# Transformer layer mixing windowed attention, convolution and pooling, then MLP

A Trainium2 kernel in Tile, and a series of changes to it. Each change is traced through the code, then its result is given.

The kernel processes 2048 tokens in four blocks of 512: norm, projections, three mixers and the output projection, and then runs the MLP over two halves of 1024 tokens. Each fp32 operand of the projections is split into a high and a low float32r part, and `mm3` adds three matmuls per chunk in PSUM. The scalar engine makes high parts and exponentials, the vector and GPSIMD engines make low parts and elementwise results, and the sync engine issues most DMAs. Tiles come from tagged rings whose slots are reused only after all readers have finished, and Tile's semaphores order every read after the writes that stand before it in the code. The DMAs that copy parts of `Kd` and `q` across partitions are queued in `late`, as are the stores to `x1s`, and `flush()` issues them.

## The reference

~~~python
import math
import jax, jax.numpy as jnp
from jax import lax
import numpy as np
D_MODEL = 1024
BATCH = 1
SEQ = 2048
DEPTH = 1
HEAD_DIM = 64
ATTN_WIDTH = D_MODEL // 2
CONV_WIDTH = D_MODEL // 4
POOL_WIDTH = D_MODEL // 4
MIX_WIDTH = ATTN_WIDTH + CONV_WIDTH + POOL_WIDTH
N_Q_HEADS = ATTN_WIDTH // HEAD_DIM
N_KV_HEADS = 2
KV_WIDTH = N_KV_HEADS * HEAD_DIM
CONV_K = 3
POOL_WINDOWS = (2, 4, 8, 16)
POOL_GROUP = POOL_WIDTH // len(POOL_WINDOWS)
IN_WIDTH = ATTN_WIDTH + 2 * KV_WIDTH + 3 * CONV_WIDTH + POOL_WIDTH
D_FF = 4 * D_MODEL
WINDOW = 128
BLOCK = 128
N_BUCKETS = 32
MAX_DISTANCE = 128
EPS = 1e-6
NEG = -1e30
kernel_name = "hymba_style_conv_swa_pool_hybrid"
def rmsnorm(x, g):
    xf = x.astype(jnp.float32)
    y = xf * lax.rsqrt(jnp.mean(xf * xf, axis=-1, keepdims=True) + EPS)
    return (y * g.astype(jnp.float32)).astype(x.dtype)
def t5_causal_bucket(dist):
    n = jnp.maximum(dist, 0)
    max_exact = N_BUCKETS // 2
    nf = jnp.maximum(n, 1).astype(jnp.float32)
    large = max_exact + (jnp.log(nf / max_exact) / math.log(MAX_DISTANCE / max_exact)
                         * (N_BUCKETS - max_exact)).astype(jnp.int32)
    large = jnp.minimum(large, N_BUCKETS - 1)
    return jnp.where(n < max_exact, n, large)
def sliding_window_attention(q, k, v, sinks, rel_bias):
    B, S = q.shape[0], q.shape[1]
    nb = S // BLOCK
    G = N_Q_HEADS // N_KV_HEADS
    qb = q.reshape(B, nb, BLOCK, N_KV_HEADS, G, HEAD_DIM)
    kb = k.reshape(B, nb, BLOCK, N_KV_HEADS, HEAD_DIM)
    vb = v.reshape(B, nb, BLOCK, N_KV_HEADS, HEAD_DIM)
    pad = ((0, 0), (1, 0), (0, 0), (0, 0), (0, 0))
    k_band = jnp.concatenate([jnp.pad(kb, pad)[:, :-1], kb], axis=2)
    v_band = jnp.concatenate([jnp.pad(vb, pad)[:, :-1], vb], axis=2)
    scale = 1.0 / math.sqrt(HEAD_DIM)
    scores = jnp.einsum('bnqhgd,bnkhd->bnhgqk', qb, k_band).astype(jnp.float32) * scale
    qi = jnp.arange(BLOCK, dtype=jnp.int32)[:, None] + BLOCK
    kj = jnp.arange(2 * BLOCK, dtype=jnp.int32)[None, :]
    dist = qi - kj
    bias = rel_bias.astype(jnp.float32)[t5_causal_bucket(dist)]
    bias = jnp.transpose(bias, (2, 0, 1)).reshape(N_KV_HEADS, G, BLOCK, 2 * BLOCK)
    band_ok = (dist >= 0) & (dist < WINDOW)
    kpos = jnp.arange(nb, dtype=jnp.int32)[:, None] * BLOCK - BLOCK + kj
    valid = band_ok[None] & (kpos >= 0)[:, None, :]
    scores = jnp.where(valid[None, :, None, None], scores + bias, NEG)
    sink = sinks.astype(jnp.float32).reshape(1, 1, N_KV_HEADS, G, 1, 1)
    m = jnp.maximum(jnp.max(scores, axis=-1, keepdims=True), sink)
    p = jnp.exp(scores - m)
    denom = jnp.sum(p, axis=-1, keepdims=True) + jnp.exp(sink - m)
    probs = (p / denom).astype(v.dtype)
    out = jnp.einsum('bnhgqk,bnkhd->bnqhgd', probs, v_band)
    return out.reshape(B, S, ATTN_WIDTH)
def short_conv_mixer(b_gate, c_gate, hc, conv_w):
    u = c_gate * hc
    y = lax.conv_general_dilated(
        u, conv_w[:, None, :].astype(u.dtype), window_strides=(1,),
        padding=[(CONV_K - 1, 0)], dimension_numbers=('NWC', 'WIO', 'NWC'),
        feature_group_count=CONV_WIDTH)
    return b_gate * y
def multiscale_pool_mixer(p, pool_w, pool_scale):
    B, S = p.shape[0], p.shape[1]
    pf = p.astype(jnp.float32)
    cs = jnp.pad(jnp.cumsum(pf, axis=1), ((0, 0), (1, 0), (0, 0)))
    t = jnp.arange(S, dtype=jnp.int32)
    means = []
    for gi, w in enumerate(POOL_WINDOWS):
        csg = cs[:, :, gi * POOL_GROUP:(gi + 1) * POOL_GROUP]
        upper = csg[:, 1:]
        lower = jnp.pad(csg, ((0, 0), (w - 1, 0), (0, 0)))[:, :S]
        count = jnp.minimum(t + 1, w).astype(jnp.float32)[None, :, None]
        means.append((upper - lower) / count)
    pooled = jnp.concatenate(means, axis=-1) - pf
    pooled = pooled.reshape(B, S, len(POOL_WINDOWS), POOL_GROUP)
    mixed = jnp.einsum('bsgc,gcd->bsgd', pooled, pool_w.astype(jnp.float32)).reshape(B, S, POOL_WIDTH)
    return (mixed * pool_scale.astype(jnp.float32)).astype(p.dtype)
def setup_inputs(seed: int = 0) -> dict:
    key = jax.random.key(seed)
    ks = jax.random.split(key, 14)
    f32 = jnp.float32
    nrm = lambda k, shape, s: jax.random.normal(k, shape, f32) * s
    return {
        "x": nrm(ks[0], (BATCH, SEQ, D_MODEL), 1.0),
        "norm1": 1.0 + nrm(ks[1], (DEPTH, D_MODEL), 0.02),
        "w_in": nrm(ks[2], (DEPTH, D_MODEL, IN_WIDTH), D_MODEL ** -0.5),
        "conv_w": nrm(ks[3], (DEPTH, CONV_K, CONV_WIDTH), CONV_K ** -0.5),
        "sinks": nrm(ks[4], (DEPTH, N_Q_HEADS), 0.5),
        "pool_w": nrm(ks[5], (DEPTH, len(POOL_WINDOWS), POOL_GROUP, POOL_GROUP), POOL_GROUP ** -0.5),
        "pool_scale": 1.0 + nrm(ks[6], (DEPTH, POOL_WIDTH), 0.02),
        "w_out": nrm(ks[7], (DEPTH, MIX_WIDTH, D_MODEL), MIX_WIDTH ** -0.5),
        "norm2": 1.0 + nrm(ks[8], (DEPTH, D_MODEL), 0.02),
        "w1": nrm(ks[9], (DEPTH, D_MODEL, D_FF), D_MODEL ** -0.5),
        "w2": nrm(ks[10], (DEPTH, D_FF, D_MODEL), D_FF ** -0.5),
        "rel_bias": nrm(ks[11], (N_BUCKETS, N_Q_HEADS), 0.2),
        "final_norm": 1.0 + nrm(ks[12], (D_MODEL,), 0.02),
    }
def reference(x, norm1, w_in, conv_w, sinks, pool_w, pool_scale, w_out, norm2, w1, w2, rel_bias, final_norm):
    splits = np.cumsum([ATTN_WIDTH, KV_WIDTH, KV_WIDTH, CONV_WIDTH, CONV_WIDTH, CONV_WIDTH]).tolist()
    for l in range(DEPTH):
        h = rmsnorm(x, norm1[l])
        proj = h @ w_in[l]
        q, k, v, b_gate, c_gate, hc, p = jnp.split(proj, splits, axis=-1)
        attn_out = sliding_window_attention(q, k, v, sinks[l], rel_bias)
        conv_out = short_conv_mixer(b_gate, c_gate, hc, conv_w[l])
        pool_out = multiscale_pool_mixer(p, pool_w[l], pool_scale[l])
        mixed = jnp.concatenate([attn_out, conv_out, pool_out], axis=-1)
        x = x + mixed @ w_out[l]
        h2 = rmsnorm(x, norm2[l])
        x = x + jnp.square(jax.nn.relu(h2 @ w1[l])) @ w2[l]
    return rmsnorm(x, final_norm)
_drawn_inputs = setup_inputs
def setup_inputs(seed=0):
    import zlib
    import numpy as np
    out = dict(_drawn_inputs(seed))
    spreads = {}
    factors = {'norm1': 3.039,
     'sinks': 64.0,
     'pool_scale': 30.387,
     'norm2': 13.27,
     'rel_bias': 3.468,
     'final_norm': 8.313}
    for name, (base, spread) in spreads.items():
        noise = np.random.default_rng([zlib.crc32(name.encode()), seed]).standard_normal(out[name].shape)
        drawn = base * np.exp(spread * noise) if base else spread * noise
        out[name] = __import__('jax').numpy.asarray(drawn.astype(out[name].dtype))
    for name, factor in factors.items():
        out[name] = (out[name] * factor).astype(out[name].dtype)
    return out
~~~

## The kernel

This version passes the check below.

~~~python
import math
from contextlib import ExitStack
import numpy as np
import concourse.bass as bass
import concourse.tile as tile
from concourse import mybir
from concourse._compat import with_exitstack
from concourse.masks import make_identity
F32 = mybir.dt.float32
F32R = mybir.dt.float32r
I32 = mybir.dt.int32
AF = mybir.ActivationFunctionType
ALU = mybir.AluOpType
AX = mybir.AxisListType
PSUM = bass.MemoryType.PSUM
DRAM = bass.MemoryType.DRAM
P = 128
D = 1024
KC = D // P
S = 2048
T = 512
NB = S // T
HD = 64
NH = 8
NKV = 2
DFF = 4096
NBUCKET = 32
MAXDIST = 128
WINDOW = 128
EPS = 1e-6
NEG = -1e30
POOL_WINDOWS = (2, 4, 8, 16)
ELEN = 384
PG1, PG2, PGF = 0, 8, 16
PCW = 24
PPS = 30
PIW = 32
PIC = 34
PSK = PIC + 32
NPAR = PSK + NH
IN_ORDER = (4, 0, 1, 5, 2, 3, 12, 13, 8, 10, 6, 9, 11, 7)
HALF = S // 2
NBK = HALF // T
FCH = 8
FPC = DFF // FCH // P
def f32(ap):
    return ap.bitcast(F32)
@with_exitstack
def tile_trunk(
    ctx: ExitStack,
    tc: tile.TileContext,
    xT: bass.AP,
    win: bass.AP,
    wout: bass.AP,
    w1: bass.AP,
    w2: bass.AP,
    par: bass.AP,
    rel: bass.AP,
    oneh: bass.AP,
    pw: bass.AP,
    outT: bass.AP,
):
    nc = tc.nc
    pe, act, dve, gp, sp = nc.tensor, nc.scalar, nc.vector, nc.gpsimd, nc.sync
    cst = ctx.enter_context(tc.tile_pool(name="cst", bufs=1, side="left"))
    wp = ctx.enter_context(tc.tile_pool(name="wp", bufs=2, side="left"))
    dr = ctx.enter_context(tc.tile_pool(name="dr", bufs=1, space=DRAM))
    def opened(name, **kw):
        st = ExitStack()
        return st.enter_context(tc.tile_pool(name=name, reuse_waits="tile", **kw)), st
    seq = []
    for b in range(NB):
        seq += [win[c] for c in IN_ORDER]
        seq += [wout[c] for c in range(KC)]
    for h in range(2):
        for c in range(FCH):
            seq.append(w1[c * FPC])
            if c:
                seq += [w2[c - 1, i] for i in range(4)]
            seq += [w1[c * FPC + f] for f in range(1, FPC)]
        seq += [w2[FCH - 1, i] for i in range(4)]
    raws, parts = [], []
    SPLIT_LEAD = 2
    pH = None
    def w_load():
        i = len(raws)
        if i < len(seq):
            t = wp.tile([P, D], F32, tag="raw", name=f"wr{i}", bufs=2)
            sp.dma_start(t, seq[i])
            raws.append(t)
    def w_split(eng=gp):
        i = len(parts)
        r = raws[i].rearrange("p (k c) -> p k c", k=KC)
        if i < len(seq) - 1:
            hi = wp.tile([P, KC, P], F32R, tag="whi", name=f"wh{i}", bufs=3)
            lo = wp.tile([P, KC, P], F32R, tag="wlo", name=f"wl{i}", bufs=3)
            act.copy(hi, r)
            eng.tensor_tensor(out=lo, in0=r, in1=f32(hi), op=ALU.subtract)
            parts.append(([hi[:, m] for m in range(KC)], [lo[:, m] for m in range(KC)]))
            return
        his, los = [], []
        for d in range(2):
            hi = pH.tile([P, FPC, P], F32R, tag=f"hh0_{d}", name=f"wh{i}_{d}")
            lo = pH.tile([P, FPC, P], F32R, tag=f"hl0_{d}", name=f"wl{i}_{d}")
            rd = r[:, d * FPC : (d + 1) * FPC]
            act.copy(hi, rd)
            eng.tensor_tensor(out=lo, in0=rd, in1=f32(hi), op=ALU.subtract)
            his += [hi[:, m] for m in range(FPC)]
            los += [lo[:, m] for m in range(FPC)]
        parts.append((his, los))
    used = [0]
    late = []
    def w_next(ahead=SPLIT_LEAD):
        i = used[0]
        used[0] += 1
        while len(parts) <= min(i + ahead, len(seq) - 1):
            while len(raws) <= min(len(parts) + 1, len(seq) - 1):
                w_load()
            w_split()
        flush()
        return parts[i]
    def flush():
        while late:
            late.pop(0)()
    def mm3(ps, hi, lo, xh, xl, first, last):
        pe.matmul(ps, hi, xh, start=first, stop=False)
        pe.matmul(ps, hi, xl, start=False, stop=False)
        pe.matmul(ps, lo, xh, start=False, stop=last)
    prm = cst.tile([P, NPAR], F32, name="prm")
    ident = cst.tile([P, P], F32, name="ident")
    ones = cst.tile([P, 1], F32, name="ones")
    rstd2 = cst.tile([P, S // P], F32, name="rstd2")
    x1s = [[dr.tile([P, T], F32, name=f"x1s_{b}_{k}") for k in range(KC)] for b in range(NB)]
    esc = dr.tile([NH, P, ELEN], F32, name="esc")
    pA, sA = opened("pA", bufs=1, side="right")
    pB, sB = opened("pB", bufs=1, side="left")
    ps_mm, s1 = opened("ps_mm", bufs=3, space=PSUM)
    ps_sc, s2 = opened("ps_sc", bufs=1, space=PSUM)
    ps_tr, s3 = opened("ps_tr", bufs=2, space=PSUM)
    ps_av, s4 = opened("ps_av", bufs=1, space=PSUM)
    def tmp(name):
        return pB.tile([P, T], F32, tag="tmp", name=name, bufs=4)
    def rstd_of(accs, r, psp, tag, name):
        n = accs[0].shape[-1] // P
        ps = psp.tile([P, T], F32, tag=tag, name=f"pst_{name}")
        for j in range(n):
            for m, acc in enumerate(accs):
                pe.matmul(
                    ps[:, j : j + 1], acc[:, j * P : (j + 1) * P], ones, start=(m == 0), stop=(m == len(accs) - 1)
                )
        v = cst.tile([P, 4], F32, tag="nv", name=f"nv_{name}", bufs=2)[:, :n]
        y = cst.tile([P, 4], F32, tag="ny", name=f"ny_{name}", bufs=2)[:, :n]
        t = cst.tile([P, 4], F32, tag="nt", name=f"nt_{name}", bufs=2)[:, :n]
        dve.tensor_scalar(out=v, in0=ps[:, :n], scalar1=EPS, scalar2=None, op0=ALU.add)
        dve.tensor_scalar(
            out=y.bitcast(I32), in0=v.bitcast(I32), scalar1=-0.5, scalar2=1597463007.0,
            op0=ALU.mult, op1=ALU.add,
        )
        dve.tensor_scalar(out=v, in0=v, scalar1=-0.5, scalar2=None, op0=ALU.mult)
        for it in range(3):
            dve.tensor_tensor(out=t, in0=y, in1=y, op=ALU.mult)
            dve.tensor_tensor(out=t, in0=t, in1=v, op=ALU.mult)
            dve.scalar_tensor_tensor(
                out=(r if it == 2 else y), in0=t, scalar=1.5, in1=y, op0=ALU.add, op1=ALU.mult
            )
    def bcast(r, out, psp, tag, name):
        n = r.shape[-1]
        ps = psp.tile([P, T], F32, tag=tag, name=f"pbc_{name}")
        for j in range(n):
            pe.matmul(ps[:, j * P : (j + 1) * P], r[:, j : j + 1].to_broadcast([P, P]), ident, start=True, stop=True)
        if out is None:
            return ps[:, : n * P]
        act.copy(out, ps[:, : n * P])
        return out
    xr, xhl, rbs, nacc = {}, {}, {}, {}
    def norm_load(b, k):
        t = pA.tile([P, T], F32, tag="xr", name=f"xr{b}_{k}", bufs=KC)
        sp.dma_start(t, xT[k * P : (k + 1) * P, b * T : (b + 1) * T])
        xr[b, k] = t
    def norm_square(b, k, eng):
        if k == 0:
            nacc[b] = pB.tile([P, T], F32, tag="acc", name=f"acc{b}")
            act.activation(nacc[b], xr[b, k], AF.Square)
            return
        sq = tmp(f"sq{b}_{k}")
        act.activation(sq, xr[b, k], AF.Square)
        eng.tensor_tensor(out=nacc[b], in0=nacc[b], in1=sq, op=ALU.add)
    nr = {}
    def norm_rstd(b):
        nr[b] = cst.tile([P, 4], F32, tag="nr", name=f"r1_{b}", bufs=2)
        rstd_of([nacc[b]], nr[b], ps_tr, "tr", f"n1_{b}")
    def norm_bcast(b):
        rbs[b] = pB.tile([P, T], F32, tag="rb", name=f"rb{b}")
        bcast(nr[b], rbs[b], ps_tr, "tr", f"n1_{b}")
    def norm_apply(b, k):
        if k == 0:
            xhl[b] = (
                pA.tile([P, KC, T], F32R, tag="xh", name=f"xh{b}"), pA.tile([P, KC, T], F32R, tag="xl", name=f"xl{b}")
            )
        xh, xl = xhl[b]
        g = prm[:, PG1 + k : PG1 + k + 1]
        if b == 0:
            act.activation(xh[:, k], xr[b, k], AF.Copy, scale=g)
            dve.scalar_tensor_tensor(
                out=xl[:, k], in0=xr[b, k], scalar=g, in1=f32(xh[:, k]), op0=ALU.mult, op1=ALU.subtract
            )
            return
        hf = tmp(f"hf{b}_{k}")
        dve.scalar_tensor_tensor(out=hf, in0=xr[b, k], scalar=g, in1=rbs[b], op0=ALU.mult, op1=ALU.mult)
        act.copy(xh[:, k], hf)
        dve.tensor_tensor(out=xl[:, k], in0=hf, in1=f32(xh[:, k]), op=ALU.subtract)
    dve.memset(ones, 1.0 / D)
    warm = cst.tile([P, 1], F32, name="warm")
    act.dma_start(prm, par)
    act.activation(warm, ones, AF.Exp)
    for k in range(KC):
        norm_load(0, k)
        if k in (0, 2, 4):
            w_load()
    make_identity(nc, ident)
    for k in range(KC + 2):
        if k < KC:
            norm_apply(0, k)
        if k in (0, 2, 4):
            w_split(dve)
        if k >= 2:
            norm_square(0, k - 2, gp)
    bias = pA.tile([P, NH, 2 * P], F32, name="bias")
    def build_bias():
        oh = pA.tile([P, ELEN], F32, tag="pth", name="oh", bufs=3)
        rl = pA.tile([P, NH], F32, name="rl")
        gp.memset(oh, 0.0)
        gp.memset(rl, 1.0)
        sp.dma_start(oh[0 : NBUCKET + 1], oneh)
        sp.dma_start(rl[0:NBUCKET], rel)
        ps = ps_tr.tile([P, T], F32, tag="tr", name="pse")
        pe.matmul(ps[:NH, :ELEN], rl, oh, start=True, stop=True)
        e = tmp("e8")
        act.copy(e[:NH, :ELEN], ps[:NH, :ELEN])
        sp.dma_start(esc[:], e[:NH, :ELEN].unsqueeze(1).to_broadcast([NH, P, ELEN]))
        full = esc[:]
        skew = bass.AP(full.tensor, full.offset + P - 1, [[ELEN - 1, P], [P * ELEN, NH], [1, 2 * P]])
        sp.dma_start(bias, skew)
    pwh = cst.tile([P, 2, P], F32R, name="pwh")
    pwl = cst.tile([P, 2, P], F32R, name="pwl")
    pwr = pA.tile([P, 2, P], F32, tag="ptl", name="pwr", bufs=3)
    gp.memset(pwr, 0.0)
    def load_pw():
        for g in range(4):
            o = (g % 2) * 64
            sp.dma_start(pwr[o : o + 64, g // 2, o : o + 64], pw[g])
    def build_pw():
        act.copy(pwh, pwr)
        dve.tensor_tensor(out=pwl, in0=pwr, in1=f32(pwh), op=ALU.subtract)
    Kd = pA.tile([P, 4, P + T], F32R, name="Kd")
    VV = pA.tile([P, 5, NKV, P], F32R, name="VV")
    uu = pB.tile([P, 2, 2 + T], F32, name="uu")
    pp = pB.tile([P, 2, 16 + T], F32, name="pp")
    mxh = pB.tile([P, KC, T], F32R, name="mxh")
    mxl = pB.tile([P, KC, T], F32R, name="mxl")
    gp.memset(uu[:, :, 0:2], 0.0)
    gp.memset(pp[:, :, 0:16], 0.0)
    first = {}
    def start_first(tiles):
        ws = [w_next(0) for _ in tiles]
        xh, xl = xhl[0]
        pss = [ps_mm.tile([P, T], F32, tag="mm", name=f"pj0_{i}") for i in tiles]
        for step in range(KC + 2 * len(tiles) - 2):
            for n, ((hi, lo), ps) in enumerate(zip(ws, pss)):
                k = step - 2 * n
                if 0 <= k < KC:
                    mm3(ps, hi[k], lo[k], xh[:, k], xl[:, k], k == 0, k == KC - 1)
        first.update(zip(tiles, pss))
    def proj(b, i, mid=None, bank=None):
        if b == 0 and i in first:
            ps = first[i]
            flush()
        else:
            hi, lo = w_next()
            xh, xl = xhl[b]
            ps = ps_mm.tile([P, T], F32, tag="mm", name=f"pj{b}_{i}") if bank is None else bank
            for k in range(KC):
                if k == KC // 2 and mid:
                    mid()
                mm3(ps, hi[k], lo[k], xh[:, k], xl[:, k], k == 0, k == KC - 1)
        return ps
    def scaled(b, i, ps):
        if b:
            return ps
        z = pB.tile([P, T], F32, tag="xo", name=f"z{i}", bufs=2)
        dve.tensor_tensor(out=z, in0=ps, in1=rbs[0], op=ALU.mult)
        return z
    def do_k(b, ps):
        if b:
            gp.tensor_copy(Kd[:, :, 0:P], f32(Kd[:, :, T : T + P]))
        for g in range(NKV):
            o = g * 64
            act.copy(Kd[o : o + 64, 2 * g, P:], ps[o : o + 64])
            dve.tensor_tensor(
                out=Kd[o : o + 64, 2 * g + 1, P:], in0=ps[o : o + 64], in1=f32(Kd[o : o + 64, 2 * g, P:]),
                op=ALU.subtract,
            )
            z = 64 - o
            late.append(
                lambda o=o, z=z, g=g: sp.dma_start(
                    f32(Kd[z : z + 64, 2 * g : 2 * g + 2, P:]), f32(Kd[o : o + 64, 2 * g : 2 * g + 2, P:])
                )
            )
    def do_v(b, ps):
        vt = ps
        if b:
            vt = tmp(f"vt{b}")
            act.copy(vt, ps)
            gp.tensor_copy(VV[:, 0], f32(VV[:, 4]))
        pt = ps_tr.tile([P, T], F32, tag="tr", name=f"pvt{b}")
        for j in range(4):
            pe.transpose(pt[:, j * P : (j + 1) * P], vt[:, j * P : (j + 1) * P], ident)
        pt = pt.rearrange("p (j g d) -> p j g d", j=4, g=NKV)
        for g in range(NKV):
            hi, lo = VV[:, 1:5, g, g * HD : (g + 1) * HD], VV[:, 1:5, g, (1 - g) * HD : (2 - g) * HD]
            act.copy(hi, pt[:, :, g])
            dve.tensor_tensor(out=lo, in0=pt[:, :, g], in1=f32(hi), op=ALU.subtract)
    Q = {}
    def do_q(b, i, ps):
        q = pA.tile([P, 2, T], F32R, tag=f"q{i}", name=f"q{b}_{i}")
        ql = tmp(f"ql{b}_{i}")
        for a in range(2):
            o = a * 64
            act.copy(q[o : o + 64, a], ps[o : o + 64])
            dve.tensor_tensor(
                out=ql[o : o + 64].bitcast(F32R), in0=ps[o : o + 64], in1=f32(q[o : o + 64, a]), op=ALU.subtract
            )
            z = 64 - o
            late.append(lambda o=o, z=z, a=a: sp.dma_start(f32(q[z : z + 64, a]), ql[o : o + 64]))
        Q[b, i] = q
    def att_scores(b, j, g):
        k0 = P if (b == 0 and j == 0) else 0
        n = 2 * P - k0
        sc = ps_sc.tile([P, 4, 2 * P], F32, tag="sc", name=f"sc{b}_{j}_{g}")
        for m in range(4):
            q = Q[b, 2 * g + m // 2]
            w = q[:, m % 2, j * P : (j + 1) * P]
            c = j * P + k0
            pe.matmul(sc[:, m, k0:], w, Kd[:, 2 * g, c : c + n], start=True, stop=False)
            pe.matmul(sc[:, m, k0:], w, Kd[:, 2 * g + 1, c : c + n], start=False, stop=True)
        s = pA.tile([P, 4, 2 * P + 1], F32, tag="s", name=f"s{b}_{j}_{g}", bufs=2)
        gp.tensor_copy(s[:, :, 2 * P], prm[:, PSK + 4 * g : PSK + 4 * g + 4])
        dve.scalar_tensor_tensor(
            out=s[:, :, k0 : 2 * P], in0=sc[:, :, k0:], scalar=1.0 / math.sqrt(HD),
            in1=bias[:, 4 * g : 4 * g + 4, k0:], op0=ALU.mult, op1=ALU.add,
        )
        nm = cst.tile([P, 4], F32, tag="nm", name=f"nm{b}_{j}_{g}", bufs=2)
        den = cst.tile([P, 4], F32, tag="den", name=f"den{b}_{j}_{g}", bufs=2)
        rd = cst.tile([P, 4], F32, tag="rd", name=f"rd{b}_{j}_{g}", bufs=2)
        dve.tensor_reduce(out=nm, in_=s[:, :, k0:], op=ALU.max, axis=AX.X, negate=True)
        for m in range(4):
            act.activation(
                s[:, m, k0:], s[:, m, k0:], AF.Exp, bias=nm[:, m : m + 1], accum_out=den[:, m : m + 1]
            )
        dve.reciprocal(out=rd, in_=den)
        dve.tensor_tensor(
            out=s[:, :, k0 : 2 * P], in0=s[:, :, k0 : 2 * P], in1=rd.unsqueeze(2).to_broadcast([P, 4, n]), op=ALU.mult
        )
        return b, j, g, s
    def att_trans(b, j, g, s):
        pts = []
        for kh in range(1 if (b == 0 and j == 0) else 0, 2):
            ps = ps_tr.tile([P, T], F32, tag="tr", name=f"pt{b}_{j}_{g}_{kh}")
            for m in range(4):
                pe.transpose(ps[:, m * P : (m + 1) * P], s[:, m, kh * P : (kh + 1) * P], ident)
            ph = pA.tile([P, T], F32R, tag="pth", name=f"pth{b}_{j}_{g}_{kh}", bufs=3)
            pl = pA.tile([P, T], F32R, tag="ptl", name=f"ptl{b}_{j}_{g}_{kh}", bufs=3)
            act.copy(ph, ps)
            dve.tensor_tensor(out=pl, in0=ps, in1=f32(ph), op=ALU.subtract)
            pts.append((kh, ph, pl))
        return b, j, g, pts
    def att_av(b, j, g, pts):
        av = ps_av.tile([P, T], F32, tag="av", name=f"av{b}_{j}_{g}")
        for n, (kh, ph, pl) in enumerate(pts):
            pe.matmul(av, VV[:, j + kh, g], ph, start=(n == 0), stop=False)
            pe.matmul(av, VV[:, j + kh, g], pl, start=False, stop=(n == len(pts) - 1))
        return b, j, g, av
    def att_out(b, j, g, av, eng):
        rows, other = slice(g * HD, (g + 1) * HD), slice((1 - g) * HD, (2 - g) * HD)
        o = tmp(f"ao{b}_{j}_{g}")[rows]
        act.copy(o, av[other])
        dve.tensor_tensor(out=o, in0=av[rows], in1=o, op=ALU.add)
        o = o.rearrange("p (m q) -> p m q", m=4)
        hi = mxh[rows, 0:4, j * P : (j + 1) * P]
        lo = mxl[rows, 0:4, j * P : (j + 1) * P]
        act.copy(hi, o)
        eng.tensor_tensor(out=lo, in0=o, in1=f32(hi), op=ALU.subtract)
    ct = {}
    def do_C(b, i, ps):
        ct[i] = tmp(f"ct{b}_{i}")
        act.copy(ct[i], ps)
    def do_hc(b, i, ps):
        if b:
            gp.tensor_copy(uu[:, i, 0:2], uu[:, i, T : T + 2])
        (dve if b else gp).tensor_tensor(out=uu[:, i, 2:], in0=ps, in1=ct[i], op=ALU.mult)
        y = pB.tile([P, T], F32, tag="cy", name=f"cy{b}_{i}", bufs=1)
        w = [prm[:, PCW + 3 * i + n : PCW + 3 * i + n + 1] for n in range(3)]
        act.activation(y, uu[:, i, 2 : 2 + T], AF.Copy, scale=w[2])
        for n in (1, 0):
            dve.scalar_tensor_tensor(
                out=y, in0=uu[:, i, n : n + T], scalar=w[n], in1=y, op0=ALU.mult, op1=ALU.add
            )
        ct["y", i] = y
    def do_B(b, i, ps):
        o = tmp(f"bo{b}_{i}")
        dve.tensor_tensor(out=o, in0=ps, in1=ct["y", i], op=ALU.mult)
        act.copy(mxh[:, 4 + i], o)
        gp.tensor_tensor(out=mxl[:, 4 + i], in0=o, in1=f32(mxh[:, 4 + i]), op=ALU.subtract)
    def do_p(b, i, ps):
        if b:
            gp.tensor_copy(pp[:, i, 0:16], pp[:, i, T : T + 16])
        act.copy(pp[:, i, 16:], ps)
        x = pp[:, i]
        def add(o, src, rows, lo, sh, dst0=0):
            gp.tensor_tensor(
                out=o[rows, lo:], in0=src[rows, lo:], in1=src[rows, lo - sh : 16 + T - sh], op=ALU.add
            )
        a = pB.tile([P, 16 + T], F32, tag="ps0", name=f"ps0{b}_{i}", bufs=1)
        c = pB.tile([P, 16 + T], F32, tag="ps1", name=f"ps1{b}_{i}", bufs=1)
        up, dn, al = slice(0, 64), slice(64, 128), slice(0, 128)
        if i == 0:
            add(c, x, up, 16, 1)
            add(a, x, dn, 14, 1)
            add(c, a, dn, 16, 2)
        else:
            add(a, x, al, 2, 1)
            add(c, a, al, 4, 2)
            add(a, c, al, 8, 4)
            add(c, a, dn, 16, 8)
        ct["s", i] = ((up, c), (dn, c)) if i == 0 else ((up, a), (dn, c))
    def do_pool(b, i):
        o = tmp(f"po{b}_{i}")
        x = pp[:, i]
        for rows, c in ct["s", i]:
            dve.scalar_tensor_tensor(
                out=o[rows], in0=c[rows, 16:], scalar=prm[rows, PIW + i : PIW + i + 1], in1=x[rows, 16:],
                op0=ALU.mult, op1=ALU.subtract,
            )
            if b == 0:
                ic = prm[rows, PIC + 16 * i : PIC + 16 * i + 16]
                dve.tensor_tensor(out=o[rows, 0:16], in0=c[rows, 16:32], in1=ic, op=ALU.mult)
                dve.tensor_tensor(out=o[rows, 0:16], in0=o[rows, 0:16], in1=x[rows, 16:32], op=ALU.subtract)
        oh = tmp(f"poh{b}_{i}").bitcast(F32R)
        ol = tmp(f"pol{b}_{i}").bitcast(F32R)
        act.copy(oh, o)
        gp.tensor_tensor(out=ol, in0=o, in1=f32(oh), op=ALU.subtract)
        ct["p", i] = (oh, ol)
    def do_pmix(b, i):
        oh, ol = ct["p", i]
        ps = ps_tr.tile([P, T], F32, tag="tr", name=f"ppm{b}_{i}")
        mm3(ps, pwh[:, i], pwl[:, i], oh, ol, True, True)
        sc = prm[:, PPS + i : PPS + i + 1]
        act.activation(mxh[:, 6 + i], ps, AF.Copy, scale=sc)
        dve.scalar_tensor_tensor(
            out=mxl[:, 6 + i], in0=ps, scalar=sc, in1=f32(mxh[:, 6 + i]), op0=ALU.mult, op1=ALU.subtract
        )
    acc2 = {}
    def out_proj(b, c):
        hi, lo = w_next()
        xo = pB.tile([P, T], F32, tag="xo", name=f"xo{b}_{c}", bufs=2)
        sp.dma_start(xo, xT[c * P : (c + 1) * P, b * T : (b + 1) * T])
        ps = ps_mm.tile([P, T], F32, tag="mm", name=f"po{b}_{c}")
        for n, k in enumerate((6, 7, 4, 5, 0, 1, 2, 3)):
            mm3(ps, hi[k], lo[k], mxh[:, k], mxl[:, k], n == 0, n == KC - 1)
        dve.tensor_tensor(out=xo, in0=ps, in1=xo, op=ALU.add)
        late.append(lambda: sp.dma_start(x1s[b][c], xo))
        if c == 0:
            acc2[b] = cst.tile([P, T], F32, tag="acc2", name=f"acc2_{b}")
            act.activation(acc2[b], xo, AF.Square)
        else:
            sq = tmp(f"sr{b}_{c}")
            act.activation(sq, xo, AF.Square)
            gp.tensor_tensor(out=acc2[b], in0=acc2[b], in1=sq, op=ALU.add)
    rb2 = {}
    def norm2_bcast(h, n, psp, tag):
        b = h * NBK + n
        rb2[b] = pH.tile([P, T], F32, tag="rb", name=f"rb2_{b}", bufs=2)
        bcast(rstd2[:, 4 * b : 4 * b + 4], rb2[b], psp, tag, f"n2_{b}")
    hh, hl = {}, {}
    def norm2_apply(h, k, n):
        b = h * NBK + n
        xx = pH.tile([P, T], F32, tag="xx", name=f"xx{b}_{k}", bufs=3)
        sp.dma_start(xx, x1s[b][k])
        hf = pH.tile([P, T], F32, tag="hf", name=f"hg{b}_{k}", bufs=2)
        dve.scalar_tensor_tensor(
            out=hf, in0=xx, scalar=prm[:, PG2 + k : PG2 + k + 1], in1=rb2[b], op0=ALU.mult, op1=ALU.mult
        )
        a = pH.tile([P, T], F32R, tag=f"hh{k}_{n}", name=f"hh{b}_{k}")
        l = pH.tile([P, T], F32R, tag=f"hl{k}_{n}", name=f"hl{b}_{k}")
        act.copy(a, hf)
        dve.tensor_tensor(out=l, in0=hf, in1=f32(a), op=ALU.subtract)
        hh[h, k, n], hl[h, k, n] = a, l
    units = [(j, g) for g in range(NKV) for j in range(4)]
    evac = {4: do_k, 5: do_v}
    for i in range(4):
        evac[i] = lambda b, ps, i=i: do_q(b, i, ps)
    for i in range(2):
        evac[6 + i] = lambda b, ps, i=i: do_B(b, i, ps)
        evac[8 + i] = lambda b, ps, i=i: do_C(b, i, ps)
        evac[10 + i] = lambda b, ps, i=i: do_hc(b, i, ps)
        evac[12 + i] = lambda b, ps, i=i: do_p(b, i, ps)
    NPRE = 3
    for b in range(NB):
        if b == 0:
            start_first(IN_ORDER[:3])
            load_pw()
            norm_rstd(0)
            build_bias()
            bank = ps_sc.tile([P, 2, T], F32, tag="sc", name="pj0_q")
            first[IN_ORDER[3]] = proj(0, IN_ORDER[3], bank=bank[:, 0])
            norm_bcast(0)
            build_pw()
        for i in IN_ORDER[:NPRE]:
            ps = proj(b, i)
            evac[i](b, scaled(b, i, ps))
        if b:
            rstd_of([acc2[b - 1]], rstd2[:, 4 * b - 4 : 4 * b], ps_tr, "tr", f"n2_{b - 1}")
        st1, st2 = {}, {}
        for n, i in enumerate(IN_ORDER[NPRE:]):
            if n < KC and b + 1 < NB:
                norm_load(b + 1, n)
            def mid(n=n):
                if 2 <= n < 10:
                    st2[n] = att_trans(*st1.pop(n - 2))
            ps = proj(b, i, mid)
            if 2 <= n < 10:
                av = att_av(*st2.pop(n))
            evac[i](b, scaled(b, i, ps))
            if 2 <= n < 10:
                att_out(*av, gp)
            if n < 8:
                st1[n] = att_scores(b, *units[n])
            if n == 5:
                do_pool(b, 0)
            elif n == 7:
                do_pool(b, 1)
                do_pmix(b, 0)
            elif n == 9:
                do_pmix(b, 1)
            if 2 <= n < 6 and b + 1 < NB:
                norm_square(b + 1, n - 2, gp)
        if b + 1 == NB:
            sA.close()
            pH, sH = opened("pH", bufs=1, side="right")
        for c in range(KC):
            if b + 1 < NB:
                if c < 4:
                    norm_square(b + 1, c + 4, gp)
                elif c == 4:
                    norm_rstd(b + 1)
                else:
                    if c == 5:
                        norm_bcast(b + 1)
                    for k in {5: (0, 1), 6: (2, 3, 4), 7: (5, 6, 7)}[c]:
                        norm_apply(b + 1, k)
            else:
                if c == 0:
                    norm2_bcast(0, 0, ps_tr, "tr")
                    norm2_bcast(0, 1, ps_tr, "tr")
                norm2_apply(0, c, 0)
                norm2_apply(0, c, 1)
            out_proj(b, c)
    flush()
    for st in (sB, s4, s3, s2, s1):
        st.close()
    pY, sY = opened("pY", bufs=1, side="left")
    ps1, t1 = opened("ps1", bufs=2, space=PSUM)
    ps2, t2 = opened("ps2", bufs=2, space=PSUM)
    def tm2(name):
        return pY.tile([P, T], F32, tag="tm", name=name, bufs=5)
    hid = {}
    both = range(NBK)
    def mlp1(h, c, f):
        hi, lo = w_next()
        ps = [ps1.tile([P, T], F32, tag=f"a{n}", name=f"m{h}_{c}_{f}_{n}") for n in range(NBK)]
        for k in range(KC):
            for n in range(NBK):
                mm3(ps[n], hi[k], lo[k], hh[h, k, n], hl[h, k, n], k == 0, k == KC - 1)
        th = pY.tile([P, HALF], F32R, tag="th", name=f"th{h}_{c}_{f}", bufs=5)
        tl = pY.tile([P, HALF], F32R, tag="tl", name=f"tl{h}_{c}_{f}", bufs=5)
        for n in range(NBK):
            o = slice(n * T, (n + 1) * T)
            r = tm2(f"r{h}_{c}_{f}_{n}")
            act.activation(r, ps[n], AF.Relu)
            dve.tensor_tensor(out=r, in0=r, in1=r, op=ALU.mult)
            act.copy(th[:, o], r)
            dve.tensor_tensor(out=tl[:, o], in0=r, in1=f32(th[:, o]), op=ALU.subtract)
        hid[c, f] = (th, tl)
    def mlp2(h, c, y, after=lambda k: None):
        for i in range(4):
            hi, lo = w_next()
            for d in range(2):
                k = 2 * i + d
                ps = [ps2.tile([P, T], F32, tag=f"b{n}", name=f"o{h}_{c}_{k}_{n}") for n in both]
                for f in range(FPC):
                    th, tl = hid[c, f]
                    m = d * FPC + f
                    for n in both:
                        o = slice(n * T, (n + 1) * T)
                        mm3(ps[n], hi[m], lo[m], th[:, o], tl[:, o], f == 0, f == FPC - 1)
                for n in both:
                    dve.tensor_tensor(out=y[k, n], in0=ps[n], in1=y[k, n], op=ALU.add)
                after(k)
    def mlp2_last(c, ws, t0, w, y, after):
        n, off, o = t0 // T, t0 % T, slice(t0, t0 + w)
        for k in range(KC):
            hi, lo = ws[k // 2]
            ps = ps2.tile([P, T], F32, tag=f"b{k % 2}", name=f"ol{t0}_{k}")[:, :w]
            for f in range(FPC):
                th, tl = hid[c, f]
                m = k % 2 * FPC + f
                mm3(ps, hi[m], lo[m], th[:, o], tl[:, o], f == 0, f == FPC - 1)
            yk = y[k, n][:, off : off + w]
            dve.tensor_tensor(out=yk, in0=ps, in1=yk, op=ALU.add)
            after(k)
    acc3, r3, rb3 = {}, {}, {}
    def final_square(t0, w, k, y):
        n, o = t0 % HALF // T, t0 % T
        yk = y[k, n][:, o : o + w]
        if k == 0:
            a = pY.tile([P, T], F32, tag="acc", name=f"acc3_{t0}", bufs=2)[:, :w]
            act.activation(a, yk, AF.Square)
            acc3[t0] = [a]
            return
        if t0 < HALF:
            sq = tm2(f"sf{t0}_{k}")[:, :w]
        else:
            sq = pH.tile([P, T], F32, tag=f"{'hl' if t0 // (T // 2) % 2 else 'hh'}{k}_1", name=f"sf{t0}_{k}")[:, :w]
        act.activation(sq, yk, AF.Square)
        if k < KC - 1:
            a = acc3[t0][0]
            gp.tensor_tensor(out=a, in0=a, in1=sq, op=ALU.add)
        else:
            acc3[t0].append(sq)
    def final_rstd(t0, w):
        r3[t0] = cst.tile([P, 4], F32, tag="nr3", name=f"r3_{t0}", bufs=2)[:, : w // P]
        rstd_of(acc3[t0], r3[t0], ps1, "a0", f"n3_{t0}")
    def final_bcast(t0, w, copy=True):
        out = pY.tile([P, T], F32, tag="rb", name=f"rb3_{t0}", bufs=2)[:, :w] if copy else None
        rb3[t0] = bcast(r3[t0], out, ps1, "a1", f"n3_{t0}")
    def final_apply(t0, w, k, y, m=1):
        n, off = t0 % HALF // T, t0 % T
        if t0 < HALF:
            o = tm2(f"of{t0}_{k}")
        else:
            o = pH.tile([P, T], F32, tag=f"{'hl' if t0 // (T // 2) % 2 else 'hh'}{1 + k % 7}_0", name=f"of{t0}_{k}")
        o = o[:, : m * w].rearrange("p (m w) -> p m w", m=m)
        for j in range(m):
            dve.scalar_tensor_tensor(
                out=o[:, j], in0=y[k + j, n][:, off : off + w], scalar=prm[:, PGF + k + j : PGF + k + j + 1],
                in1=rb3[t0], op0=ALU.mult, op1=ALU.mult,
            )
        dst = outT[k * P : (k + m) * P, t0 : t0 + w].rearrange("(m p) w -> p m w", p=P)
        sp.dma_start(dst, o)
    def y_load(h, k, n):
        t = pY.tile([P, T], F32, tag=f"y{k}_{n}", name=f"y{h}_{k}_{n}")
        sp.dma_start(t, x1s[h * NBK + n][k])
        return t
    y0 = {(k, n): y_load(0, k, n) for k in range(KC) for n in both}
    y1 = {}
    for c in range(FCH):
        mlp1(0, c, 0)
        if c:
            mlp2(0, c - 1, y0)
        for f in range(1, FPC):
            mlp1(0, c, f)
            if c == 0 and f == 1:
                b = NB - 1
                rstd_of([acc2[b]], rstd2[:, 4 * b : 4 * b + 4], ps2, "b0", f"n2_{b}")
    for n in both:
        norm2_bcast(1, n, ps2, f"b{n}")
    def between(k):
        for n in both:
            final_square(n * T, T, k, y0)
            norm2_apply(1, k, n)
    mlp2(0, FCH - 1, y0, between)
    todo = [(k, n) for n in both for k in range(KC)]
    for c in range(FCH):
        mlp1(1, c, 0)
        if c == 0:
            for n in both:
                final_rstd(n * T, T)
        else:
            mlp2(1, c - 1, y1)
        for f in range(1, FPC):
            if c == 0:
                if f == 1:
                    for n in both:
                        final_bcast(n * T, T)
                for k, n in todo[(f - 1) * 6 : f * 6]:
                    final_apply(n * T, T, k, y0)
                    y1[k, n] = y_load(1, k, n)
            mlp1(1, c, f)
    ws = [w_next(0) for _ in range(4)]
    groups = [(0, T), (T, T // 2), (T + T // 2, T // 2)]
    for m, (t0, w) in enumerate(groups):
        def after(k, m=m, t0=t0, w=w):
            final_square(HALF + t0, w, k, y1)
            if m == 0:
                return
            p0, pw_ = HALF + groups[m - 1][0], groups[m - 1][1]
            if k == 1:
                final_rstd(p0, pw_)
            elif k == 2:
                final_bcast(p0, pw_)
            elif k > 3 and m == 1:
                for kk in range(2 * k - 8, 2 * k - 6):
                    final_apply(p0, pw_, kk, y1)
            elif k > 4:
                final_apply(p0, pw_, 2 * k - 10, y1, 2)
        mlp2_last(FCH - 1, ws, t0, w, y1, after)
    (p0, pw_), (t0, w) = groups[-2:]
    final_rstd(HALF + t0, w)
    final_apply(HALF + p0, pw_, 6, y1, 2)
    final_bcast(HALF + t0, w, copy=False)
    for k in range(0, KC, 2):
        final_apply(HALF + t0, w, k, y1, 2)
    for st in (t2, t1, sY, sH):
        st.close()
def _one_hot():
    oh = np.zeros((NBUCKET + 1, ELEN), np.float32)
    half = NBUCKET // 2
    for n in range(ELEN):
        dist = 2 * P - 1 - n
        if 0 <= dist < WINDOW:
            d = dist
            if dist >= half:
                d = half + int(math.log(dist / half) / math.log(MAXDIST / half) * (NBUCKET - half))
            oh[min(d, NBUCKET - 1), n] = 1.0
        else:
            oh[NBUCKET, n] = NEG
    return oh
def _params(norm1, norm2, final_norm, conv_w, pool_scale, sinks):
    par = np.zeros((P, NPAR), np.float32)
    for col, g in ((PG1, norm1[0]), (PG2, norm2[0]), (PGF, final_norm)):
        par[:, col : col + KC] = g.reshape(KC, P).T
    par[:, PCW : PCW + 6] = conv_w[0].reshape(3, 2, P).transpose(2, 1, 0).reshape(P, 6)
    par[:, PPS : PPS + 2] = pool_scale[0].reshape(2, P).T
    par[:, PSK : PSK + NH] = sinks[0]
    for i in range(2):
        for a in range(2):
            w = POOL_WINDOWS[2 * i + a]
            rows = slice(64 * a, 64 * a + 64)
            par[rows, PIW + i] = 1.0 / w
            par[rows, PIC + 16 * i : PIC + 16 * i + 16] = 1.0 / np.minimum(np.arange(16) + 1, w)
    return par
def _col_tiles(w):
    r, c = w.shape
    return w.reshape(r // P, P, c // P, P).transpose(2, 1, 0, 3).reshape(c // P, P, r)
_OUT = ("out_0_dram", (D, S), "float32")
def kernel(**inputs):
    import concourse.bacc as _bacc
    from concourse.bass_utils import run_bass_kernel_spmd as _run
    a = {k: np.asarray(v) for k, v in inputs.items()}
    w2 = a["w2"][0].reshape(FCH, FPC, P, 4, 2, P).transpose(0, 3, 2, 4, 1, 5)
    wo = a["w_out"][0]
    wo = np.concatenate([wo[: NH * HD].reshape(NKV, NH // NKV, HD, D).transpose(1, 0, 2, 3).reshape(-1, D), wo[NH * HD :]])
    host = {
        "xT": a["x"][0].T,
        "win": _col_tiles(a["w_in"][0]),
        "wout": _col_tiles(wo),
        "w1": _col_tiles(a["w1"][0]),
        "w2": w2.reshape(FCH, 4, P, D),
        "par": _params(a["norm1"], a["norm2"], a["final_norm"], a["conv_w"], a["pool_scale"], a["sinks"]),
        "rel": a["rel_bias"],
        "oneh": _one_hot(),
        "pw": a["pool_w"][0],
    }
    nc = _bacc.Bacc("TRN2", target_bir_lowering=False, num_devices=1)
    arrays, args = {}, []
    for name, v in host.items():
        v = np.ascontiguousarray(v)
        arrays[f"in_{name}_dram"] = v
        args.append(nc.dram_tensor(f"in_{name}_dram", v.shape, mybir.dt.from_np(v.dtype), kind="ExternalInput").ap())
    args.append(nc.dram_tensor(_OUT[0], _OUT[1], F32, kind="ExternalOutput").ap())
    with tile.TileContext(nc, schedule_with_timeline_sim=True) as tc:
        tile_trunk(tc, *args)
    r = _run(nc, [arrays], core_ids=[0])
    return np.ascontiguousarray(r.results[0][_OUT[0]].T)[None]
~~~

## The check

Each version is built for the chip and then run in the instruction-level simulator with its race detector on. The run must end, and the outputs must be finite and agree with the reference within bounds. A version can fail by a data race (a PSUM bank conflict among them), a semaphore race, a deadlock, NaN or inf, wrong values, a read of memory that it has not written, or a refusal by the build. The simulator fills memory that was never written with NaN and refuses most reads of bytes that still belong to an earlier tile. Tile gives a tile its slot at its first write; tiles of one tag take their slots in the order in which the code first writes them, while other ready work may be reordered; a deadlock over slots is found when the kernel is built.

## Change 1, to the kernel above

~~~diff
--- before.py
+++ after.py
@@ -397,7 +397,7 @@
     def do_hc(b, i, ps):
         if b:
             gp.tensor_copy(uu[:, i, 0:2], uu[:, i, T : T + 2])
-        (dve if b else gp).tensor_tensor(out=uu[:, i, 2:], in0=ps, in1=ct[i], op=ALU.mult)
+        dve.tensor_tensor(out=uu[:, i, 2:], in0=ps, in1=ct[i], op=ALU.mult)
         y = pB.tile([P, T], F32, tag="cy", name=f"cy{b}_{i}", bufs=1)
         w = [prm[:, PCW + 3 * i + n : PCW + 3 * i + n + 1] for n in range(3)]
         act.activation(y, uu[:, i, 2 : 2 + T], AF.Copy, scale=w[2])
@@ -549,14 +549,12 @@
             pH, sH = opened("pH", bufs=1, side="right")
         for c in range(KC):
             if b + 1 < NB:
-                if c < 4:
-                    norm_square(b + 1, c + 4, gp)
-                elif c == 4:
+                if c == 2:
                     norm_rstd(b + 1)
-                else:
-                    if c == 5:
-                        norm_bcast(b + 1)
-                    for k in {5: (0, 1), 6: (2, 3, 4), 7: (5, 6, 7)}[c]:
+                elif c == 3:
+                    norm_bcast(b + 1)
+                if c > 3:
+                    for k in range(2 * c - 8, 2 * c - 6):
                         norm_apply(b + 1, k)
             else:
                 if c == 0:
@@ -610,7 +608,7 @@
         n, off, o = t0 // T, t0 % T, slice(t0, t0 + w)
         for k in range(KC):
             hi, lo = ws[k // 2]
-            ps = ps2.tile([P, T], F32, tag=f"b{k % 2}", name=f"ol{t0}_{k}")[:, :w]
+            ps = ps2.tile([P, T], F32, tag=f"b{n}", name=f"ol{t0}_{k}")[:, :w]
             for f in range(FPC):
                 th, tl = hid[c, f]
                 m = k % 2 * FPC + f
~~~

The change runs the `do_hc` product on the vector engine in every block, removes `norm_square` from the output-projection loop while moving `norm_rstd`, `norm_bcast` and `norm_apply` to other steps, and tags the `mlp2_last` accumulators by `n`. Two things are to be checked: whether each `ps2` slot is evacuated before `mlp2_last` refills it, and whether `nacc[b + 1]` holds all eight squared chunks when `norm_rstd` reads it.

`mlp2_last` runs with `t0` of 0, 512 and 768, so `n` is 0, 1 and 1: eight tiles go to tag `b0`, then sixteen to `b1`. Each tag has two slots. A tile receives `FPC` = 4 `mm3` calls and is then read once, by `dve.tensor_tensor(out=yk, in0=ps, in1=yk, op=ALU.add)`. Tile k + 2 takes the slot that the add of tile k gave back, and that add waits only for tile k's own matmuls and for earlier work on `yk`. The slots are evacuated before they are refilled.

For a later block, `norm_square(b + 1, n - 2, gp)` runs under `if 2 <= n < 6`, which squares chunks 0 to 3. The output-projection loop goes straight to `norm_rstd(b + 1)` at `c == 2`, and no other line squares chunks 4 to 7. `nacc[b + 1]` therefore sums 512 of 1024 features, while `ones` holds 1.0 / D with D = 1024.

The mean square is about half its value and the reciprocal root about 1.41 times too large. `norm_apply` scales all eight chunks by it. Block 0 squares all eight in the prologue, so the tokens from 512 on start from a wrong normalised input.

Verdict: it gives wrong values.

Result: the version gave wrong values.

~~~text
output 0 (1, 2048, 1024): relative error 2.809e-01 (under 2e-2 is asked for); farthest at (0, 858, 959): 1.7226001024246216 for -13.339218139648438
~~~

## Change 2, to the kernel above

~~~diff
--- before.py
+++ after.py
@@ -448,7 +448,7 @@
         oh = tmp(f"poh{b}_{i}").bitcast(F32R)
         ol = tmp(f"pol{b}_{i}").bitcast(F32R)
         act.copy(oh, o)
-        gp.tensor_tensor(out=ol, in0=o, in1=f32(oh), op=ALU.subtract)
+        dve.tensor_tensor(out=ol, in0=o, in1=f32(oh), op=ALU.subtract)
         ct["p", i] = (oh, ol)
     def do_pmix(b, i):
         oh, ol = ct["p", i]
~~~

The change moves the subtraction in `do_pool` that forms the low part `ol` from the GPSIMD engine to the vector engine. Two things are to be checked: whether a `tmp` slot for `ol` can always be freed by work that does not itself wait behind this subtraction, and whether `oh` is completely written by `act.copy` before the subtraction reads it.

The `tmp` ring has four slots. At `n == 5`, `ct[0]` and the `o`, `oh` and `ol` of i = 0 fill them once `ao` of that step is released. At `n == 7`, `oh` and `ol` of i = 0 still hold two, and `o` and `oh` of i = 1 take the others once `bo` and `ao` of that step are released by readers standing earlier in the code. The new `ol` is a fifth tile, and `do_pmix(b, 0)`, which frees the old pair, follows it in the code.

The freeing work is `mm3` on the tensor engine. It reads `pwh`, `pwl` and the finished i = 0 pair, and needs one `tr` slot. The two `tr` tiles of this step's `att_trans` are drained by `act.copy(ph, ps)` and the `pl` subtraction, both ahead of `do_pool(b, 1)`. Nothing on that path waits for the new `ol`, so its slot always arrives.

`act.copy(oh, o)` writes the whole [128, 512] tile, and the subtraction names that same tile as `in1=f32(oh)`. Tile records the read after the write and makes the vector engine wait for the scalar engine's completion. `o`, `oh` and `ol` all lie in SBUF from partition 0, and `do_pmix` reads `ol` after this write.

Verdict: it passes the check.

Result: the version passed the check.

## Change 3, to the kernel above

~~~diff
--- before.py
+++ after.py
@@ -397,7 +397,7 @@
     def do_hc(b, i, ps):
         if b:
             gp.tensor_copy(uu[:, i, 0:2], uu[:, i, T : T + 2])
-        (dve if b else gp).tensor_tensor(out=uu[:, i, 2:], in0=ps, in1=ct[i], op=ALU.mult)
+        dve.tensor_tensor(out=uu[:, i, 2:], in0=ps, in1=ct[i], op=ALU.mult)
         y = pB.tile([P, T], F32, tag="cy", name=f"cy{b}_{i}", bufs=1)
         w = [prm[:, PCW + 3 * i + n : PCW + 3 * i + n + 1] for n in range(3)]
         act.activation(y, uu[:, i, 2 : 2 + T], AF.Copy, scale=w[2])
@@ -410,7 +410,7 @@
         o = tmp(f"bo{b}_{i}")
         dve.tensor_tensor(out=o, in0=ps, in1=ct["y", i], op=ALU.mult)
         act.copy(mxh[:, 4 + i], o)
-        gp.tensor_tensor(out=mxl[:, 4 + i], in0=o, in1=f32(mxh[:, 4 + i]), op=ALU.subtract)
+        dve.tensor_tensor(out=mxl[:, 4 + i], in0=o, in1=f32(mxh[:, 4 + i]), op=ALU.subtract)
     def do_p(b, i, ps):
         if b:
             gp.tensor_copy(pp[:, i, 0:16], pp[:, i, T : T + 16])
~~~

The change issues the gate product in `do_hc` for the first block, and the low-part subtraction in `do_B` for all blocks, on the vector engine instead of GPSIMD. Two things are to be checked: whether `uu[:, i, 2:]` is written before the convolution taps read it, and whether `mxl[:, 4 + i]` is formed from the finished `mxh[:, 4 + i]` before `out_proj` reads it.

In block 0, `scaled` returns `z`, an SBUF tile written by the vector engine, and `ct[i]` comes from `act.copy(ct[i], ps)`. The product reads both and writes columns 2 to 513 of `uu[:, i]`. The taps stand after it: the scalar activation reads columns 2 to 513, and the two vector taps read 1 to 512 and 0 to 511. Columns 0 and 1 come from `gp.memset(uu[:, :, 0:2], 0.0)`. Tile waits on each of these writes, the one on the same engine included, so every tap reads finished data. Later blocks already used `dve` here.

In `do_B` the vector engine makes `o`, `act.copy(mxh[:, 4 + i], o)` writes the high part, and the subtraction reads both. The copy needs nothing from the subtraction, so no circle arises on the vector queue.

`mxl` is one tile reused by every block. The write waits for the previous block's `out_proj` matmuls, which depend on nothing in this block. This block's `out_proj` reads planes 4 and 5 later in the code and waits for the vector engine's write.

Verdict: it passes the check.

Result: the version passed the check.

## Change 4, on top of change 3

This one passes the check and is taken as given; a later change starts from it.

~~~diff
--- before.py
+++ after.py
@@ -410,7 +410,7 @@
         o = tmp(f"bo{b}_{i}")
         dve.tensor_tensor(out=o, in0=ps, in1=ct["y", i], op=ALU.mult)
         act.copy(mxh[:, 4 + i], o)
-        dve.tensor_tensor(out=mxl[:, 4 + i], in0=o, in1=f32(mxh[:, 4 + i]), op=ALU.subtract)
+        gp.tensor_tensor(out=mxl[:, 4 + i], in0=o, in1=f32(mxh[:, 4 + i]), op=ALU.subtract)
     def do_p(b, i, ps):
         if b:
             gp.tensor_copy(pp[:, i, 0:16], pp[:, i, T : T + 16])
~~~

## Change 5, on top of change 4

~~~diff
--- before.py
+++ after.py
@@ -274,7 +274,6 @@
     def proj(b, i, mid=None, bank=None):
         if b == 0 and i in first:
             ps = first[i]
-            flush()
         else:
             hi, lo = w_next()
             xh, xl = xhl[b]
@@ -542,21 +541,19 @@
                 do_pmix(b, 0)
             elif n == 9:
                 do_pmix(b, 1)
-            if 2 <= n < 6 and b + 1 < NB:
+            if 2 <= n < 10 and b + 1 < NB:
                 norm_square(b + 1, n - 2, gp)
         if b + 1 == NB:
             sA.close()
             pH, sH = opened("pH", bufs=1, side="right")
         for c in range(KC):
             if b + 1 < NB:
-                if c < 4:
-                    norm_square(b + 1, c + 4, gp)
-                elif c == 4:
+                if c == 2:
                     norm_rstd(b + 1)
-                else:
-                    if c == 5:
-                        norm_bcast(b + 1)
-                    for k in {5: (0, 1), 6: (2, 3, 4), 7: (5, 6, 7)}[c]:
+                elif c == 3:
+                    norm_bcast(b + 1)
+                if c > 3:
+                    for k in range(2 * c - 8, 2 * c - 6):
                         norm_apply(b + 1, k)
             else:
                 if c == 0:
@@ -610,7 +607,7 @@
         n, off, o = t0 // T, t0 % T, slice(t0, t0 + w)
         for k in range(KC):
             hi, lo = ws[k // 2]
-            ps = ps2.tile([P, T], F32, tag=f"b{k % 2}", name=f"ol{t0}_{k}")[:, :w]
+            ps = ps2.tile([P, T], F32, tag=f"b{n}", name=f"ol{t0}_{k}")[:, :w]
             for f in range(FPC):
                 th, tl = hid[c, f]
                 m = k % 2 * FPC + f
@@ -627,10 +624,7 @@
             act.activation(a, yk, AF.Square)
             acc3[t0] = [a]
             return
-        if t0 < HALF:
-            sq = tm2(f"sf{t0}_{k}")[:, :w]
-        else:
-            sq = pH.tile([P, T], F32, tag=f"{'hl' if t0 // (T // 2) % 2 else 'hh'}{k}_1", name=f"sf{t0}_{k}")[:, :w]
+        sq = tm2(f"sf{t0}_{k}")[:, :w]
         act.activation(sq, yk, AF.Square)
         if k < KC - 1:
             a = acc3[t0][0]
@@ -639,17 +633,13 @@
             acc3[t0].append(sq)
     def final_rstd(t0, w):
         r3[t0] = cst.tile([P, 4], F32, tag="nr3", name=f"r3_{t0}", bufs=2)[:, : w // P]
-        rstd_of(acc3[t0], r3[t0], ps1, "a0", f"n3_{t0}")
+        rstd_of(acc3[t0], r3[t0], ps2, f"b{t0 // T % 2}", f"n3_{t0}")
     def final_bcast(t0, w, copy=True):
         out = pY.tile([P, T], F32, tag="rb", name=f"rb3_{t0}", bufs=2)[:, :w] if copy else None
-        rb3[t0] = bcast(r3[t0], out, ps1, "a1", f"n3_{t0}")
+        rb3[t0] = bcast(r3[t0], out, ps2, f"b{t0 // T % 2}", f"n3_{t0}")
     def final_apply(t0, w, k, y, m=1):
         n, off = t0 % HALF // T, t0 % T
-        if t0 < HALF:
-            o = tm2(f"of{t0}_{k}")
-        else:
-            o = pH.tile([P, T], F32, tag=f"{'hl' if t0 // (T // 2) % 2 else 'hh'}{1 + k % 7}_0", name=f"of{t0}_{k}")
-        o = o[:, : m * w].rearrange("p (m w) -> p m w", m=m)
+        o = tm2(f"of{t0}_{k}")[:, : m * w].rearrange("p (m w) -> p m w", m=m)
         for j in range(m):
             dve.scalar_tensor_tensor(
                 out=o[:, j], in0=y[k + j, n][:, off : off + w], scalar=prm[:, PGF + k + j : PGF + k + j + 1],
@@ -701,25 +691,22 @@
     for m, (t0, w) in enumerate(groups):
         def after(k, m=m, t0=t0, w=w):
             final_square(HALF + t0, w, k, y1)
-            if m == 0:
-                return
-            p0, pw_ = HALF + groups[m - 1][0], groups[m - 1][1]
-            if k == 1:
-                final_rstd(p0, pw_)
-            elif k == 2:
-                final_bcast(p0, pw_)
-            elif k > 3 and m == 1:
-                for kk in range(2 * k - 8, 2 * k - 6):
-                    final_apply(p0, pw_, kk, y1)
-            elif k > 4:
-                final_apply(p0, pw_, 2 * k - 10, y1, 2)
+            if m:
+                p0, pw_ = groups[m - 1]
+                p0 += HALF
+                if k == 1:
+                    final_rstd(p0, pw_)
+                elif k == 3:
+                    final_bcast(p0, pw_)
+                elif k > 3:
+                    for kk in range(2 * k - 8, 2 * k - 6, T // pw_):
+                        final_apply(p0, pw_, kk, y1, T // pw_)
         mlp2_last(FCH - 1, ws, t0, w, y1, after)
-    (p0, pw_), (t0, w) = groups[-2:]
-    final_rstd(HALF + t0, w)
-    final_apply(HALF + p0, pw_, 6, y1, 2)
-    final_bcast(HALF + t0, w, copy=False)
+    p0, pw_ = HALF + groups[-1][0], groups[-1][1]
+    final_rstd(p0, pw_)
+    final_bcast(p0, pw_, copy=False)
     for k in range(0, KC, 2):
-        final_apply(HALF + t0, w, k, y1, 2)
+        final_apply(p0, pw_, k, y1, 2)
     for st in (t2, t1, sY, sH):
         st.close()
 def _one_hot():
~~~

The change drops the `flush()` for precomputed projections, reschedules the next block's norm steps, and moves final-norm scratch to the `tm` and `ps2` rings with a regrouped tail. Two things are to be checked: whether the queued copies into `Kd` and `q` are issued before `att_scores` reads those rows, and whether `tm` and `ps2` slots are released without waiting on later work in the same ring.

`start_first(IN_ORDER[:3])` puts tiles 4, 0 and 1 into `first`, and `first[IN_ORDER[3]]` adds tile 5. For these four, `proj` now returns without `flush()`. `do_k` queues two closures in `late`, and `do_q` queues two for each of tiles 0 and 1, making six. The step `n == 0` takes tile 5 from `first` too, and then calls `att_scores(0, 0, 0)`.

Its first matmul uses `w = q[:, m % 2, j * P : (j + 1) * P]` of `Q[0, 0]` over 128 rows. Only rows 0 to 63 of plane 0 were written, by `act.copy`; rows 64 to 127 come solely from a queued DMA. The next `flush()` is inside `w_next` at `n == 1`, after this read in the code, so Tile even orders that DMA behind the matmul. The stationary operand `q0_0` is read with half its rows unwritten. `Kd` rows 64 to 127 are missing likewise, but they stream in after the stationary load.

In the tail, `tm` has five slots and each `ps2` tag two, freed by earlier adds, copies and DMAs. The fault comes long before.

Verdict: it reads memory that it has not written, or goes out of bounds.

Result: the version read memory that it had not written, or went out of bounds.

~~~text
RuntimeError: Attempt to read data for sbuf tensor q0_0_388 (id: 68) accessed memory that's partially uninitialized
~~~

## Change 6, to the kernel above

~~~diff
--- before.py
+++ after.py
@@ -639,17 +639,13 @@
             acc3[t0].append(sq)
     def final_rstd(t0, w):
         r3[t0] = cst.tile([P, 4], F32, tag="nr3", name=f"r3_{t0}", bufs=2)[:, : w // P]
-        rstd_of(acc3[t0], r3[t0], ps1, "a0", f"n3_{t0}")
+        rstd_of(acc3[t0], r3[t0], ps2, f"b{t0 // T % 2}", f"n3_{t0}")
     def final_bcast(t0, w, copy=True):
         out = pY.tile([P, T], F32, tag="rb", name=f"rb3_{t0}", bufs=2)[:, :w] if copy else None
-        rb3[t0] = bcast(r3[t0], out, ps1, "a1", f"n3_{t0}")
+        rb3[t0] = bcast(r3[t0], out, ps2, f"b{t0 // T % 2}", f"n3_{t0}")
     def final_apply(t0, w, k, y, m=1):
         n, off = t0 % HALF // T, t0 % T
-        if t0 < HALF:
-            o = tm2(f"of{t0}_{k}")
-        else:
-            o = pH.tile([P, T], F32, tag=f"{'hl' if t0 // (T // 2) % 2 else 'hh'}{1 + k % 7}_0", name=f"of{t0}_{k}")
-        o = o[:, : m * w].rearrange("p (m w) -> p m w", m=m)
+        o = tm2(f"of{t0}_{k}")[:, : m * w].rearrange("p (m w) -> p m w", m=m)
         for j in range(m):
             dve.scalar_tensor_tensor(
                 out=o[:, j], in0=y[k + j, n][:, off : off + w], scalar=prm[:, PGF + k + j : PGF + k + j + 1],
~~~

The change takes the PSUM tiles of `final_rstd` and `final_bcast` from `ps2` instead of `ps1`, and every output tile of `final_apply` from the `tm` ring instead of partly from `pH`. Two things are to be checked: whether the two slots of each `ps2` tag suffice for these tiles beside the `mlp2_last` accumulators, and whether each `tm` slot is reused only after its output DMA has read it.

`mlp2_last` alternates its accumulators between `b0` and `b1`, and each is released by its `dve` add. The norm tiles use `f"b{t0 // T % 2}"`, with `t0` of 1024, 1536 and 1792 giving `b0`, `b1` and `b1`. In the second group, `b0` is first written by k = 0, the rstd tile, k = 2, the broadcast, k = 4 and k = 6. The rstd tile is drained by the vector engine's EPS add, and the broadcast by `act.copy`. Its matmuls need `r3`, computed before k = 2, so each tile waits only for earlier work and two slots suffice. In the third group `b1` carries k = 1, the rstd tile, the broadcast and k = 3, 5 and 7 in the same way. The last broadcast stays in `b1` with no later tile in its ring. The first half's 0 and 512 map to `b0` and `b1`, between two `mlp2` calls.

The `tm` ring has five slots. A `final_apply` tile fills at most 2 × 256 = 512 columns, is written by the vector engine and is read by `sp.dma_start(dst, o)`. Its release depends on that DMA, so a sixth tile waits for completion. The tail's squares remain in `pH`, and the DMA waits on nothing later in the ring.

Verdict: it passes the check.

Result: the version passed the check.

## Change 7, on top of change 6

~~~diff
--- before.py
+++ after.py
@@ -397,7 +397,7 @@
     def do_hc(b, i, ps):
         if b:
             gp.tensor_copy(uu[:, i, 0:2], uu[:, i, T : T + 2])
-        (dve if b else gp).tensor_tensor(out=uu[:, i, 2:], in0=ps, in1=ct[i], op=ALU.mult)
+        dve.tensor_tensor(out=uu[:, i, 2:], in0=ps, in1=ct[i], op=ALU.mult)
         y = pB.tile([P, T], F32, tag="cy", name=f"cy{b}_{i}", bufs=1)
         w = [prm[:, PCW + 3 * i + n : PCW + 3 * i + n + 1] for n in range(3)]
         act.activation(y, uu[:, i, 2 : 2 + T], AF.Copy, scale=w[2])
@@ -542,7 +542,7 @@
                 do_pmix(b, 0)
             elif n == 9:
                 do_pmix(b, 1)
-            if 2 <= n < 6 and b + 1 < NB:
+            if 2 <= n < 10 and b + 1 < NB:
                 norm_square(b + 1, n - 2, gp)
         if b + 1 == NB:
             sA.close()
@@ -610,7 +610,7 @@
         n, off, o = t0 // T, t0 % T, slice(t0, t0 + w)
         for k in range(KC):
             hi, lo = ws[k // 2]
-            ps = ps2.tile([P, T], F32, tag=f"b{k % 2}", name=f"ol{t0}_{k}")[:, :w]
+            ps = ps2.tile([P, T], F32, tag=f"b{n}", name=f"ol{t0}_{k}")[:, :w]
             for f in range(FPC):
                 th, tl = hid[c, f]
                 m = k % 2 * FPC + f
@@ -627,10 +627,7 @@
             act.activation(a, yk, AF.Square)
             acc3[t0] = [a]
             return
-        if t0 < HALF:
-            sq = tm2(f"sf{t0}_{k}")[:, :w]
-        else:
-            sq = pH.tile([P, T], F32, tag=f"{'hl' if t0 // (T // 2) % 2 else 'hh'}{k}_1", name=f"sf{t0}_{k}")[:, :w]
+        sq = tm2(f"sf{t0}_{k}")[:, :w]
         act.activation(sq, yk, AF.Square)
         if k < KC - 1:
             a = acc3[t0][0]
@@ -697,25 +694,22 @@
     for m, (t0, w) in enumerate(groups):
         def after(k, m=m, t0=t0, w=w):
             final_square(HALF + t0, w, k, y1)
-            if m == 0:
-                return
-            p0, pw_ = HALF + groups[m - 1][0], groups[m - 1][1]
-            if k == 1:
-                final_rstd(p0, pw_)
-            elif k == 2:
-                final_bcast(p0, pw_)
-            elif k > 3 and m == 1:
-                for kk in range(2 * k - 8, 2 * k - 6):
-                    final_apply(p0, pw_, kk, y1)
-            elif k > 4:
-                final_apply(p0, pw_, 2 * k - 10, y1, 2)
+            if m:
+                p0, pw_ = groups[m - 1]
+                p0 += HALF
+                if k == 1:
+                    final_rstd(p0, pw_)
+                elif k == 3:
+                    final_bcast(p0, pw_)
+                elif k > 3:
+                    for kk in range(2 * k - 8, 2 * k - 6, T // pw_):
+                        final_apply(p0, pw_, kk, y1, T // pw_)
         mlp2_last(FCH - 1, ws, t0, w, y1, after)
-    (p0, pw_), (t0, w) = groups[-2:]
-    final_rstd(HALF + t0, w)
-    final_apply(HALF + p0, pw_, 6, y1, 2)
-    final_bcast(HALF + t0, w, copy=False)
+    p0, pw_ = HALF + groups[-1][0], groups[-1][1]
+    final_rstd(p0, pw_)
+    final_bcast(p0, pw_, copy=False)
     for k in range(0, KC, 2):
-        final_apply(HALF + t0, w, k, y1, 2)
+        final_apply(p0, pw_, k, y1, 2)
     for st in (t2, t1, sY, sH):
         st.close()
 def _one_hot():
~~~

The change puts the `do_hc` product on the vector engine, widens the `norm_square` range in the projection loop, tags `mlp2_last` accumulators by `n`, uses `tm` for all later final squares, and regroups the tail. Two things are to be checked: whether each chunk's square enters `nacc[b + 1]` exactly once, and whether the `tm` ring can hold the last square in `acc3` until `final_rstd` reads it.

The projection loop now calls `norm_square(b + 1, n - 2, gp)` under `if 2 <= n < 10`, which covers chunks 0 to 7. The output-projection loop still runs `if c < 4:` with `norm_square(b + 1, c + 4, gp)`, which covers chunks 4 to 7. Only `k == 0` starts `nacc` afresh; every other call adds its square on top. `nacc[b + 1]` thus holds twelve chunk squares, with 4 to 7 counted twice, when `norm_rstd(b + 1)` runs at `c == 4`.

`ones` divides by D = 1024 features, so the mean square is about 1.5 times its value and the reciprocal root about 0.82 times. `norm_apply` scales the inputs of blocks 1 to 3 by it, and their projections are wrong.

`tm` has five slots. In the tail, the last square of a group is held through k = 0, which uses the `acc` tag, and k = 1, which takes one more slot; `final_rstd` then reads it. For the first half, two held squares stand beside the `r` tiles of one `mlp1`, which are released by their subtractions. The ring holds; the doubled squares spoil the output.

Verdict: it gives wrong values.

Result: the version gave wrong values.

~~~text
output 0 (1, 2048, 1024): relative error 1.108e-01 (under 2e-2 is asked for); farthest at (0, 1767, 955): 4.41657018661499 for -1.7650697231292725
~~~
